# A change to a kernel

A Trainium2 kernel in Tile. Each change is traced through the code before it is run; then its result is given, and at the end why.

## The inputs

From the reference program:

~~~python
D_MODEL = 1024
BATCH = 1
SEQ = 1024
DEPTH = 1
FOX_HEADS = 8
FOX_HEAD_DIM = 64
FOX_WIDTH = FOX_HEADS * FOX_HEAD_DIM
RET_HEADS = 4
RET_HEAD_DIM = 128
RET_WIDTH = RET_HEADS * RET_HEAD_DIM
MIX_WIDTH = FOX_WIDTH + RET_WIDTH
D_FF = 4 * D_MODEL
Q_BLOCK = 128
RET_CHUNK = 128
ROPE_BASE = 10000.0
EPS = 1e-6
N_MOD = 6
IN_COLS = 4 * FOX_WIDTH + FOX_HEADS + 4 * RET_WIDTH
kernel_name = "hybrid_fox_retention_adaln_block"
_drawn_inputs = setup_inputs
def setup_inputs(seed: int = 0) -> dict:
    key = jax.random.key(seed)
    ks = jax.random.split(key, 16)
    nrm = jax.random.normal
    f32 = jnp.float32
    return {
        "x": nrm(ks[0], (BATCH, SEQ, D_MODEL), f32),
        "c": nrm(ks[1], (BATCH, D_MODEL), f32),
        "w_ada": nrm(ks[2], (DEPTH, D_MODEL, N_MOD * D_MODEL), f32) * (0.5 * D_MODEL ** -0.5),
        "b_ada": nrm(ks[3], (DEPTH, N_MOD * D_MODEL), f32) * 0.02,
        "w_in": nrm(ks[4], (DEPTH, D_MODEL, IN_COLS), f32) * D_MODEL ** -0.5,
        "b_forget": 2.0 + 0.5 * nrm(ks[5], (DEPTH, FOX_HEADS), f32),
        "q_norm_gain": 1.0 + 0.05 * nrm(ks[6], (DEPTH, FOX_HEAD_DIM), f32),
        "k_norm_gain": 1.0 + 0.05 * nrm(ks[7], (DEPTH, FOX_HEAD_DIM), f32),
        "fox_out_gain": 1.0 + 0.05 * nrm(ks[8], (DEPTH, FOX_HEADS, FOX_HEAD_DIM), f32),
        "ret_out_gain": 1.0 + 0.05 * nrm(ks[9], (DEPTH, RET_HEADS, RET_HEAD_DIM), f32),
        "w_out": nrm(ks[10], (DEPTH, MIX_WIDTH, D_MODEL), f32) * MIX_WIDTH ** -0.5,
        "w_mlp_in": nrm(ks[11], (DEPTH, D_MODEL, D_FF), f32) * D_MODEL ** -0.5,
        "w_mlp_out": nrm(ks[12], (DEPTH, D_FF, D_MODEL), f32) * D_FF ** -0.5,
    }
def setup_inputs(seed=0):
    import zlib
    import numpy as np
    out = dict(_drawn_inputs(seed))
    spreads = {}
    factors = {'b_forget': 2.821,
     'q_norm_gain': 8.0,
     'k_norm_gain': 8.0,
     'fox_out_gain': 8.0,
     'ret_out_gain': 8.0}
    for name, (base, spread) in spreads.items():
        noise = np.random.default_rng([zlib.crc32(name.encode()), seed]).standard_normal(out[name].shape)
        drawn = base * np.exp(spread * noise) if base else spread * noise
        out[name] = __import__('jax').numpy.asarray(drawn.astype(out[name].dtype))
    for name, factor in factors.items():
        out[name] = (out[name] * factor).astype(out[name].dtype)
    return out
~~~

## The kernel

This version passes the check below.

~~~python
import math
from contextlib import ExitStack
import numpy as np
import concourse.bass as bass
import concourse.tile as tile
from concourse import mybir
from concourse.masks import make_identity, make_upper_triangular
from concourse._compat import with_exitstack
F32 = mybir.dt.float32
F32R = mybir.dt.float32r
AF = mybir.ActivationFunctionType
ALU = mybir.AluOpType
AX = mybir.AxisListType
PSUM = bass.MemoryType.PSUM
DRAM = bass.MemoryType.DRAM
P = 128
S = 1024
D = 1024
NT = S // P
NK = D // P
FH, FD = 8, 64
RH, RD = 4, 128
FW = FH * FD
RW = RH * RD
DFF = 4 * D
EPS = 1e-6
OFF_FL = 4 * FW
OFF_R = OFF_FL + FH
CH = 512
NEG = -3.0e38
GAMMA = [1.0 - 2.0 ** (-5.0 - h) for h in range(RH)]
def _log1p_coefs(deg=10):
    k = np.arange(200)
    node = 0.5 + 0.5 * np.cos(np.pi * (k + 0.5) / 200)
    p = np.polynomial.chebyshev.Chebyshev.fit(node, np.log1p(node) / node, deg, domain=[0, 1])
    return [float(v) for v in p.convert(kind=np.polynomial.Polynomial).coef]
@with_exitstack
def tile_block(
    ctx: ExitStack,
    tc: tile.TileContext,
    x: bass.AP,
    c: bass.AP,
    w_ada: bass.AP,
    b_ada: bass.AP,
    w_in: bass.AP,
    b_forget: bass.AP,
    q_gain: bass.AP,
    k_gain: bass.AP,
    fox_gain: bass.AP,
    ret_gain: bass.AP,
    w_out: bass.AP,
    w_up: bass.AP,
    w_down: bass.AP,
    rope: bass.AP,
    rconst: bass.AP,
    out: bass.AP,
):
    nc = tc.nc
    V, A, G, T, Q = nc.vector, nc.scalar, nc.gpsimd, nc.tensor, nc.sync
    cp = ctx.enter_context(tc.tile_pool(name="cp", bufs=1))
    wp = ctx.enter_context(tc.tile_pool(name="wp", bufs=1))
    dp = ctx.enter_context(tc.tile_pool(name="dp", bufs=1, space=DRAM))
    def tagged(tag, bufs):
        def make(shape, name, dt=F32):
            return wp.tile(shape, dt, tag=tag, name=name, bufs=bufs)
        return make
    s8 = tagged("s8", 18)
    mr = tagged("mr", 2)
    f4 = tagged("f4", 5)
    raw = tagged("raw", 2)
    ra = tagged("ra", 1)
    t2 = tagged("t2", 3)
    r2 = tagged("r2", 4)
    def f32(ap):
        return ap.bitcast(F32)
    ident = cp.tile([P, P], F32, name="ident")
    make_identity(nc, ident)
    tri = cp.tile([P, P], F32, name="tri")
    G.memset(tri, 1.0)
    G.affine_select(out=tri, in_=tri, compare_op=ALU.is_ge, fill=0.0, base=0, pattern=[[1, P]], channel_multiplier=-1)
    sm = cp.tile([P, 210], F32, name="sm")
    used = [0]
    def cols(n):
        used[0] += n
        return sm[:, used[0] - n : used[0]]
    ones, mhalf, e_base, qkg, kgc, bfc = (cols(1) for _ in range(6))
    r_x, c_sb, c_act = cols(8), cols(8), cols(8)
    rc = cols(12)
    bT = cols(48)
    mcol = cols(48)
    st_a, st_b = [cols(8) for _ in range(2)], [cols(4) for _ in range(2)]
    V.memset(ones, 1.0)
    V.memset(mhalf, -0.5)
    V.memset(e_base, math.e)
    def mod(m, k):
        return mcol[:, 8 * m + k : 8 * m + k + 1]
    rows_d = dp.tile([4, D], F32, name="rows_d")
    z_d = dp.tile([FH, S], F32, name="z_d")
    lf_d = dp.tile([FH, S], F32, name="lf_d")
    nc_d = dp.tile([FH, S], F32, name="nc_d")
    gf_d = dp.tile([S, FW], F32, name="gf_d")
    mixr_d = dp.tile([NT // 2, P, 4 * CH], F32, name="mixr_d")
    def rsqrt_(ap, n):
        G.tensor_tensor(ap, ap, mhalf.to_broadcast([P, n]), op=ALU.pow)
    def split_w(raw_ap, h_ap, l_ap, eng=V):
        A.copy(h_ap, raw_ap)
        eng.tensor_tensor(l_ap, raw_ap, f32(h_ap), op=ALU.subtract)
    px = ctx.enter_context(tc.tile_pool(name="px", bufs=1, space=PSUM))
    p1 = ExitStack()
    pr_ = p1.enter_context(tc.tile_pool(name="pr", bufs=3, space=PSUM))
    pb = p1.enter_context(tc.tile_pool(name="pb", bufs=4, space=PSUM))
    def xbank(name):
        return px.tile([P, CH], F32, tag="x", name=name)
    def bank(name):
        return pb.tile([P, CH], F32, tag="b", name=name)
    def rbank(name):
        return pr_.tile([P, CH], F32, tag="r", name=name)
    wada_v = w_ada.rearrange("(p j) e -> p j e", j=8)
    x_v = x.rearrange("(g i p) d -> g p i d", i=2, p=P)
    win_v = w_in.rearrange("(k p) e -> p k e", p=P)
    Q.dma_start(c_sb, c.rearrange("(p j) -> p j", j=8))
    ada_m = {}
    def load_ada_m(k):
        ada_m[k] = s8([P, 8, 2, P], f"wam{k}")
        for m in range(2):
            Q.dma_start(ada_m[k][:, :, m, :], wada_v[:, :, m * D + k * P : m * D + (k + 1) * P])
    early = []
    bsb = t2([48, P], "bsb")
    Q.dma_start(bsb, b_ada.rearrange("(a p) -> a p", p=P))
    load_ada_m(0)
    xg = []
    for g in range(4):
        xg.append(s8([P, 2, D], f"x{g}"))
        for i in range(2):
            Q.dma_start(xg[g][:, i, :], x_v[g][:, i, :])
        if g == 1:
            wr = raw([P, 2, CH], "wr_first")
            Q.dma_start(wr, win_v[:, 0:2, OFF_R + 3 * RW : OFF_R + 4 * RW])
            early.append(wr)
            load_ada_m(1)
        if g == 2:
            load_ada_m(2)
    A.activation(c_act, c_sb, AF.Sigmoid)
    V.tensor_tensor(c_act, c_act, c_sb, op=ALU.mult)
    bps = xbank("bps")
    T.transpose(bps[:, :48], bsb, ident[:48, :48])
    V.tensor_copy(bT, bps[:, :48])
    for m in (1, 4):
        V.tensor_scalar(bT[:, 8 * m : 8 * m + 8], bT[:, 8 * m : 8 * m + 8], 1.0, None, op0=ALU.add)
    def ada_sum(w, n=8):
        for j in range(2):
            V.tensor_scalar(w[:, j], w[:, j], c_act[:, j : j + 1], None, op0=ALU.mult)
        for j in range(2, n):
            a = w[:, j % 2]
            V.scalar_tensor_tensor(a, w[:, j], c_act[:, j : j + 1], a, op0=ALU.mult, op1=ALU.add)
    def ada_cols(w, ms, k, n=8):
        ps = xbank(f"mps{ms[0]}_{k}")
        rows = [(0, ones), (1, ones)] + [(j, c_act[:, j : j + 1]) for j in range(n, 8)]
        for i, m in enumerate(ms):
            for r, (j, rhs) in enumerate(rows):
                T.matmul(ps[:, i : i + 1], w[:, j, i, :], rhs, start=(r == 0), stop=(r == len(rows) - 1))
        for i, m in enumerate(ms):
            V.tensor_tensor(mod(m, k), ps[:, i : i + 1], bT[:, 8 * m + k : 8 * m + k + 1], op=ALU.add)
    def ada_piece(m, k):
        w = ra([P, 8, 1, P], f"wa{m}_{k}")
        Q.dma_start(w[:, :, 0, :], wada_v[:, :, m * D + k * P : m * D + (k + 1) * P])
        ada_sum(w)
        ada_cols(w, [m], k)
    def norm_x(t):
        xt = xg[t // 2][:, t % 2, :]
        rr = r_x[:, t : t + 1]
        for n in range(2):
            sq = r2([P, CH], f"xsq{t}{n}")
            A.activation(sq, xt[:, n * CH : (n + 1) * CH], AF.Square, accum_out=st_a[n][:, t : t + 1])
        V.tensor_tensor(rr, st_a[0][:, t : t + 1], st_a[1][:, t : t + 1], op=ALU.add)
        V.tensor_scalar(rr, rr, 1.0 / D, EPS, op0=ALU.mult, op1=ALU.add)
        rsqrt_(rr, 1)
        V.tensor_scalar(xt, xt, rr, None, op0=ALU.mult)
    hT = {}
    def make_hT(k, t0, n):
        if k not in hT:
            hT[k] = s8([P, 2, S], f"hT{k}", F32R)
        ht = hT[k]
        tp = rbank(f"tp{k}_{t0}")[:, : n * P]
        for i in range(n):
            t = t0 + i
            T.transpose(tp[:, i * P : (i + 1) * P], xg[t // 2][:, t % 2, k * P : (k + 1) * P], ident)
        h32 = t2([P, CH], f"h32_{k}_{t0}")[:, : n * P]
        A.activation(h32, tp, AF.Identity, bias=mod(0, k), scale=mod(1, k))
        hs = slice(t0 * P, (t0 + n) * P)
        V.tensor_copy(ht[:, 0, hs], h32)
        G.tensor_tensor(ht[:, 1, hs], h32, f32(ht[:, 0, hs]), op=ALU.subtract)
    def load_win(k, col, name):
        wr = raw([P, 2, CH], f"wr_{name}_{k}")
        Q.dma_start(wr, win_v[:, k : k + 2, col : col + CH])
        return wr
    def proj_group(name, col, half, evac, hook=None, toks=None, leng=V):
        toks = toks or range(4 * half, 4 * half + 4)
        ps, wr = {}, None
        for k in range(NK):
            if hook:
                hook(k)
            if k % 2 == 0:
                wr = early.pop(0) if early else load_win(k, col, f"{name}{half}")
            ws = f4([P, 2, CH], f"ws_{name}{half}_{k}", F32R)
            split_w(wr[:, k % 2, :], ws[:, 0, :], ws[:, 1, :], leng)
            for n, t in enumerate(toks):
                if k == 0:
                    ps[t] = (bank if n < 4 else rbank)(f"pp_{name}_{t}")
                hh = hT[k][:, 0, t * P : (t + 1) * P]
                hl = hT[k][:, 1, t * P : (t + 1) * P]
                T.matmul(ps[t], hh, ws[:, 0, :], start=(k == 0), stop=False)
                T.matmul(ps[t], hh, ws[:, 1, :], start=False, stop=False)
                T.matmul(ps[t], hl, ws[:, 0, :], start=False, stop=(k == NK - 1))
        for t in toks:
            evac(t, ps[t])
    def proj_block(name, col, evac, hook=None):
        for half in range(2):
            proj_group(name, col, half, evac, hook)
    def copy_out(t, dst, src):
        if t % 2 == 0:
            A.copy(dst, src)
        else:
            V.tensor_copy(dst, src)
    nat = {}
    def nat_tile(name, t):
        if (name, t // 4) not in nat:
            nat[name, t // 4] = s8([P, 4, CH], f"{name}{t // 4}")
        return nat[name, t // 4][:, t % 4, :]
    fox = {}
    def fox_tile(name, n):
        if (name, n) not in fox:
            fox[name, n] = s8([P, 2, NT, P], f"{name}{n}")
        return fox[name, n]
    def fox_pair_of(name, pr):
        return fox[name, pr // 2][:, pr % 2]
    def evac_fox(name):
        def go(t, ps):
            if name != "fv":
                sq = t2([P, CH], f"sq_{name}{t}")
                A.activation(sq, ps, AF.Square)
            for n in range(2):
                d = fox_tile(name, n)[:, :, t, :]
                (A.copy if n == 0 else V.tensor_copy)(d, ps[:, n * 256 : (n + 1) * 256].rearrange("p (a d) -> p a d", d=P))
            if name == "fv":
                return
            st = st_a[t % 2]
            V.tensor_reduce(st, sq.rearrange("p (h d) -> p h d", d=FD), axis=AX.X, op=ALU.add)
            V.tensor_scalar(st, st, 1.0 / FD, EPS, op0=ALU.mult, op1=ALU.add)
            rsqrt_(st, FH)
            for n in range(2):
                d = fox_tile(name, n)[:, :, t, :].rearrange("p a (h d) -> p a h d", d=FD)
                r = st[:, 4 * n : 4 * n + 4].rearrange("p (a h) -> p a h", h=2).unsqueeze(3).to_broadcast([P, 2, 2, FD])
                G.tensor_tensor(d, d, r, op=ALU.mult)
        return go
    tabs = {}
    def evac_rope(name):
        def go(t, ps):
            d = nat_tile(name, t)
            if name == "rk":
                V.tensor_tensor(
                    d.rearrange("p (h d) -> p h d", d=RD),
                    ps.rearrange("p (h d) -> p h d", d=RD),
                    rc[:, 0:4].unsqueeze(2).to_broadcast([P, RH, RD]),
                    op=ALU.mult,
                )
            else:
                copy_out(t, d, ps)
            dv = d.rearrange("p (a d) -> p a d", d=64)
            ac = r2([P, 2 * RH, 64], f"ac_{name}{t}")
            as_ = r2([P, 2 * RH, 64], f"as_{name}{t}")
            cs = tabs["cs"]
            G.tensor_tensor(ac, dv, cs[:, t, 0:64].unsqueeze(1).to_broadcast([P, 2 * RH, 64]), op=ALU.mult)
            G.tensor_tensor(as_, dv, cs[:, t, 64:128].unsqueeze(1).to_broadcast([P, 2 * RH, 64]), op=ALU.mult)
            V.tensor_tensor(dv[:, 0::2, :], ac[:, 0::2, :], as_[:, 1::2, :], op=ALU.subtract)
            V.tensor_tensor(dv[:, 1::2, :], as_[:, 0::2, :], ac[:, 1::2, :], op=ALU.add)
        return go
    def load_gain(g):
        t = f4([P, CH], f"gain_{g.tensor.name}")
        Q.dma_start(t, g.partition_broadcast(P))
        return t
    def evac_rg(t, ps):
        d = nat_tile("gr", t)
        A.activation(d, ps, AF.Sigmoid)
        V.tensor_tensor(d, ps, d, op=ALU.mult)
        G.tensor_tensor(d, d, tabs["ret"], op=ALU.mult)
    def evac_og(t, ps):
        sg = t2([P, CH], f"sgf{t}")
        A.activation(sg, ps, AF.Sigmoid)
        G.tensor_tensor(sg, sg, tabs["fox"], op=ALU.mult)
        Q.dma_start(gf_d[t * P : (t + 1) * P, :], sg)
    def forget_logits():
        wfr = t2([P, NK, 40], "wfr")
        V.memset(wfr, 0.0)
        for o in (0, 32):
            Q.dma_start(wfr[:, :, o : o + FH], win_v[:, :, OFF_FL : OFF_FL + FH])
        wf = t2([P, NK, 40], "wf", F32R)
        V.tensor_copy(wf, wfr)
        V.tensor_tensor(wf[:, :, 32:40], wfr[:, :, 0:8], f32(wf[:, :, 0:8]), op=ALU.subtract)
        zz = s8([P, 2, S], "zz")
        z, zl = zz[:, 0, :], zz[:, 1, :]
        for half in range(2):
            fp = bank(f"fp{half}")
            hs = slice(half * CH, (half + 1) * CH)
            for k in range(NK):
                T.matmul(fp[:40, :], wf[:, k, :], hT[k][:, 0, hs], start=(k == 0), stop=False)
                T.matmul(fp[:40, :], wf[:, k, :], hT[k][:, 1, hs], start=False, stop=(k == NK - 1))
            A.copy(zl[:FH, hs], fp[32:40, :])
            V.scalar_tensor_tensor(z[:FH, hs], fp[:FH, :], bfc[:FH, :], zl[:FH, hs], op0=ALU.add, op1=ALU.add)
        Q.dma_start(z_d, z[:FH, :])
    def log_gates():
        W = S // 16
        zt = t2([P, 4, W], "zt")
        zz, e, p_, u = (zt[:, n, :] for n in range(4))
        Q.dma_start(zz, z_d.rearrange("h (a w) -> (h a) w", w=W))
        V.scalar_tensor_tensor(u, zz, -1.0, zz, op0=ALU.mult, op1=ALU.min)
        V.tensor_scalar(zz, zz, 0.0, None, op0=ALU.min)
        G.tensor_tensor(e, e_base.to_broadcast([P, W]), u, op=ALU.pow)
        co = _log1p_coefs()
        G.tensor_scalar(p_, e, co[-1], co[-2], op0=ALU.mult, op1=ALU.add)
        for a in reversed(co[:-2]):
            G.tensor_tensor(p_, p_, e, op=ALU.mult)
            G.tensor_scalar(p_, p_, a, None, op0=ALU.add)
        G.tensor_tensor(p_, p_, e, op=ALU.mult)
        G.tensor_tensor(p_, zz, p_, op=ALU.subtract)
        Q.dma_start(lf_d.rearrange("h (a w) -> (h a) w", w=W), p_)
    def forget_cumsum():
        cc = s8([P, 2, S], "cc")
        Q.dma_start(cc[:FH, 0, :], lf_d)
        V.tensor_tensor_scan(
            cc[:FH, 1, :], ones[:FH, :].to_broadcast([FH, S]), cc[:FH, 0, :], 0.0, op0=ALU.mult, op1=ALU.subtract
        )
        Q.dma_start(nc_d, cc[:FH, 1, :])
    mix_ret = {}
    def retention():
        st = None
        for ch in range(NT):
            q, k, v, gr = (nat[n, ch // 4][:, ch % 4, :] for n in ("rq", "rk", "rv", "gr"))
            hd = [slice(r * RD, (r + 1) * RD) for r in range(RH)]
            qp = rbank(f"rqp{ch}")
            for r in range(RH):
                T.transpose(qp[:, hd[r]], q[:, hd[r]], ident)
            qT = r2([P, CH], f"rqT{ch}")
            A.copy(qT, qp)
            yield
            kp = rbank(f"rkp{ch}")
            for r in range(RH):
                T.transpose(kp[:, hd[r]], k[:, hd[r]], ident)
            kT = r2([P, CH], f"rkT{ch}")
            A.copy(kT, kp)
            yield
            ip = rbank(f"rip{ch}")
            for r in range(RH):
                T.matmul(ip[:, hd[r]], kT[:, hd[r]], qT[:, hd[r]], start=True, stop=True)
            V.tensor_tensor(
                kT.rearrange("p (h d) -> p h d", d=P),
                ip.rearrange("p (h d) -> p h d", d=P),
                tri.unsqueeze(1).to_broadcast([P, RH, P]),
                op=ALU.mult,
            )
            yield
            op = rbank(f"rop{ch}")
            for r in range(RH):
                T.matmul(op[:, hd[r]], kT[:, hd[r]], v[:, hd[r]], start=True, stop=(ch == 0))
                if ch:
                    T.matmul(op[:, hd[r]], qT[:, hd[r]], st[:, hd[r]], start=False, stop=True)
            yield
            if ch + 1 < NT:
                up = rbank(f"rup{ch}")
                for r in range(RH):
                    T.matmul(up[:, hd[r]], k[:, hd[r]], v[:, hd[r]], start=True, stop=True)
                new = r2([P, CH], f"rst{ch}")
                gb = rc[:, 8:12].unsqueeze(2).to_broadcast([P, RH, P])
                nv, uv = new.rearrange("p (h d) -> p h d", d=P), up.rearrange("p (h d) -> p h d", d=P)
                if st is None:
                    V.tensor_tensor(nv, uv, gb, op=ALU.mult)
                else:
                    V.tensor_tensor(new, up, st, op=ALU.add)
                    G.tensor_tensor(nv, nv, gb, op=ALU.mult)
                st = new
            yield
            o = r2([P, CH], f"ro{ch}")
            A.activation(o, op, AF.Square)
            s = st_b[ch % 2]
            ov = o.rearrange("p (h d) -> p h d", d=P)
            V.tensor_reduce(s, ov, axis=AX.X, op=ALU.add)
            V.scalar_tensor_tensor(s, s, 1.0 / RD, rc[:, 4:8], op0=ALU.mult, op1=ALU.add)
            rsqrt_(s, RH)
            V.tensor_tensor(
                ov, op.rearrange("p (h d) -> p h d", d=P), s.unsqueeze(2).to_broadcast([P, RH, P]), op=ALU.mult
            )
            G.tensor_tensor(o, o, gr, op=ALU.mult)
            yield
            mp = rbank(f"rmp{ch}")
            for r in range(RH):
                T.transpose(mp[:, hd[r]], o[:, hd[r]], ident)
            if ch % 2 == 0:
                mix_ret[ch // 2] = mr([P, 2, 2, CH], f"mixr{ch // 2}", F32R)
            mx = mix_ret[ch // 2][:, ch % 2]
            A.copy(mx[:, 0, :], mp)
            V.tensor_tensor(mx[:, 1, :], mp, f32(mx[:, 0, :]), op=ALU.subtract)
            if ch % 2:
                Q.dma_start(mixr_d[ch // 2], f32(mix_ret[ch // 2].rearrange("p c m e -> p (c m e)")))
            yield
    ret = retention()
    pieces = [(m, k) for m in (2, 3, 4, 5) for k in range(NK)]
    tick = [0]
    def ada_hook(k):
        tick[0] += 1
        if pieces and tick[0] % 5 in (0, 2):
            ada_piece(*pieces.pop(0))
    def ret_hook(n):
        def go(k):
            ada_hook(k)
            for _ in range(n):
                next(ret, None)
        return go
    def first_hook(k):
        if k + 3 < NK:
            load_ada_m(k + 3)
        ada_sum(ada_m[k], 6)
        ada_cols(ada_m[k], [0, 1], k, 6)
        make_hT(k, 0, 4)
        if k == 0:
            norm_x(4)
            norm_x(5)
        make_hT(k, 4, 2)
    for t in range(4):
        norm_x(t)
    tabs["ret"] = load_gain(ret_gain)
    proj_group("rg", OFF_R + 3 * RW, 0, evac_rg, first_hook, range(6), G)
    norm_x(6)
    norm_x(7)
    proj_group("rg", OFF_R + 3 * RW, 1, evac_rg, lambda k: make_hT(k, 6, 2), range(6, 8))
    Q.dma_start(rc, rconst)
    for r in range(2):
        Q.dma_start(qkg[r * FD : (r + 1) * FD, :], q_gain.unsqueeze(1))
        Q.dma_start(kgc[r * FD : (r + 1) * FD, :], k_gain.unsqueeze(1))
    Q.dma_start(bfc[:FH, :], b_forget.unsqueeze(1))
    V.scalar_tensor_tensor(qkg, qkg, 1.0 / math.sqrt(FD), kgc, op0=ALU.mult, op1=ALU.mult)
    tabs["cs"] = f4([P, NT, P], "cs")
    Q.dma_start(tabs["cs"], rope.rearrange("(t p) e -> p t e", p=P))
    forget_logits()
    proj_group("rq", OFF_R, 0, evac_rope("rq"), ada_hook)
    log_gates()
    proj_group("rq", OFF_R, 1, evac_rope("rq"), ada_hook)
    forget_cumsum()
    proj_block("rk", OFF_R + RW, evac_rope("rk"), ada_hook)
    def evac_rv(t, ps):
        copy_out(t, nat_tile("rv", t), ps)
    proj_group("rv", OFF_R + 2 * RW, 0, evac_rv, ada_hook)
    proj_group("rv", OFF_R + 2 * RW, 1, evac_rv, ret_hook(2))
    proj_group("fq", 0, 0, evac_fox("fq"), ret_hook(2))
    proj_group("fq", 0, 1, evac_fox("fq"), ret_hook(1))
    proj_block("fk", FW, evac_fox("fk"), ret_hook(1))
    proj_group("fv", 2 * FW, 0, evac_fox("fv"), ret_hook(1))
    tabs["fox"] = load_gain(fox_gain)
    proj_group("fv", 2 * FW, 1, evac_fox("fv"), ret_hook(1))
    assert not pieces
    lo, hi = slice(0, 64), slice(64, 128)
    ROWS = ((lo, hi), (hi, lo))
    mix_fox = [None] * 4
    nm2 = [r_x, c_sb]
    den2 = [cols(16) for _ in range(2)]
    rr2 = [cols(8) for _ in range(2)]
    def prep_pair(pr):
        k32 = ra([P, S], f"k32_{pr}")
        for half in (1, 0):
            tp = xbank(f"ktp{pr}{half}")
            for i in range(4):
                T.transpose(tp[:, i * P : (i + 1) * P], fox_pair_of("fk", pr)[:, half * 4 + i, :], ident)
            V.tensor_copy(k32[:, half * CH : (half + 1) * CH], tp)
        kt = [s8([P, 2, S], f"kt{pr}{n}", F32R) for n in range(2)]
        for n, (own, oth) in enumerate(ROWS):
            A.copy(kt[n][own, 0, :], k32[own, :])
            V.tensor_copy(kt[n][oth, 0, :], k32[own, :])
            V.tensor_tensor(kt[n][own, 1, :], k32[own, :], f32(kt[n][own, 0, :]), op=ALU.subtract)
        yield kt
        q32 = ra([P, S], f"q32_{pr}")
        for half in (1, 0):
            tp = xbank(f"qtp{pr}{half}")
            for i in range(4):
                T.transpose(tp[:, i * P : (i + 1) * P], fox_pair_of("fq", pr)[:, half * 4 + i, :], ident)
            V.tensor_scalar(q32[:, half * CH : (half + 1) * CH], tp, qkg, None, op0=ALU.mult)
        qt = s8([P, 2, S], f"qt{pr}", F32R)
        wh = s8([P, 2, S], f"wh{pr}")
        for n in range(2):
            Q.dma_start(wh[:, n, :], nc_d[2 * pr + n, :].partition_broadcast(P))
        for n, (own, oth) in enumerate(ROWS):
            A.copy(qt[own, n, :], q32[own, :])
            V.tensor_tensor(qt[oth, n, :], q32[own, :], f32(qt[own, n, :]), op=ALU.subtract)
        yield qt, wh
    for n, m in enumerate((2, 5, 4, 3)):
        gp = rbank(f"gp{m}")
        T.transpose(gp[:8, :P], mcol[:, 8 * m : 8 * m + 8], ident)
        gs = t2([8, P], f"gs{m}")
        V.tensor_copy(gs, gp[:8, :P])
        Q.dma_start(rows_d[n, :].rearrange("(k p) -> k p", p=P), gs)
    def prep_all(pr):
        g = prep_pair(pr)
        kt = next(g)
        return kt, *next(g)
    proj_group("og", 3 * FW, 0, evac_og, ret_hook(1))
    first = prep_pair(0)
    ops = (next(first),)
    proj_group("og", 3 * FW, 1, evac_og, ret_hook(1))
    ops += next(first)
    assert next(ret, None) is None
    p1.close()
    p2 = ExitStack()
    pS = p2.enter_context(tc.tile_pool(name="pS", bufs=2, space=PSUM))
    pT = p2.enter_context(tc.tile_pool(name="pT", bufs=2, space=PSUM))
    pA = p2.enter_context(tc.tile_pool(name="pA", bufs=1, space=PSUM))
    def fox_scores(pr, n, i, ops, den, p):
        kt, qt, wh = ops
        own = ROWS[n][0]
        W = (i + 1) * P
        dg = slice(i * P, W)
        G.affine_select(
            out=wh[:, n, dg], in_=wh[:, n, dg], compare_op=ALU.is_ge, fill=NEG, base=0, pattern=[[-1, P]], channel_multiplier=1
        )
        sp = pS.tile([P, S], F32, tag="S", name=f"S{pr}{n}{i}")
        for c0 in range(0, W, CH):
            c_ = slice(c0, min(c0 + CH, W))
            T.matmul(sp[:, c_], qt[:, n, dg], kt[n][:, 0, c_], start=True, stop=False)
            T.matmul(sp[:, c_], qt[own, n, dg], kt[n][own, 1, c_], start=False, stop=True)
        mc = nm2[n][:, i : i + 1]
        V.tensor_tensor_reduce(p[:, :W], sp[:, :W], wh[:, n, :W], -1.0, 3.4e38, op0=ALU.add, op1=ALU.min, accum_out=mc)
        A.activation(p[:, :W], p[:, :W], AF.Exp, bias=mc, scale=-1.0, accum_out=den[:, 2 * i + n : 2 * i + n + 1])
    def fox_values(pr, n, g, ps, av, j):
        i0 = max(j - 4 * g, 0)
        cs_ = slice(i0 * P, CH)
        tp = pT.tile([P, CH], F32, tag="T", name=f"pt{pr}{n}{g}{j}")
        for i in range(i0, 4):
            T.transpose(tp[:, i * P : (i + 1) * P], ps[i][:, j * P : (j + 1) * P], ident)
        pt = r2([P, CH], f"pT{pr}{n}{g}{j}")
        (V.tensor_copy if j % 4 == 3 else A.copy)(pt[:, cs_], tp[:, cs_])
        own = ROWS[n][0]
        T.matmul(
            av[own, cs_],
            fox_pair_of("fv", pr)[:, j, n * FD : (n + 1) * FD],
            pt[:, cs_],
            start=(j == 0),
            stop=(j == 4 * g + 3),
        )
    def finish_half(pr, g, av, den):
        gt = raw([P, 4, P], f"gt{pr}{g}")
        Q.dma_start(
            gt, gf_d[4 * g * P : (4 * g + 4) * P, pr * P : (pr + 1) * P].rearrange("(t p) d -> p t d", p=P)
        )
        at = t2([P, CH], f"avT{pr}{g}")
        V.tensor_copy(at, av)
        nb = xbank(f"nb{pr}{g}")
        for i in range(4):
            T.transpose(nb[:, i * P : (i + 1) * P], at[:, i * P : (i + 1) * P], ident)
        o = t2([P, CH], f"o{pr}{g}")
        A.activation(o, nb, AF.Square)
        ov = o.rearrange("p (a d) -> p a d", d=FD)
        rr = rr2[g]
        dn = den[:, 8 * g : 8 * g + 8]
        V.tensor_reduce(rr, ov, axis=AX.X, op=ALU.add)
        V.scalar_tensor_tensor(dn, dn, EPS, dn, op0=ALU.mult, op1=ALU.mult)
        V.scalar_tensor_tensor(rr, rr, 1.0 / FD, dn, op0=ALU.mult, op1=ALU.add)
        rsqrt_(rr, 8)
        V.tensor_tensor(
            ov, nb.rearrange("p (a d) -> p a d", d=FD), rr.unsqueeze(2).to_broadcast([P, 8, FD]), op=ALU.mult
        )
        G.tensor_tensor(o, o, gt.rearrange("p t d -> p (t d)"), op=ALU.mult)
        if mix_fox[pr] is None:
            mix_fox[pr] = s8([P, 2, S], f"mixf{pr}", F32R)
        mx = mix_fox[pr]
        tp = xbank(f"mtp{pr}{g}")
        for i in range(4):
            T.transpose(tp[:, i * P : (i + 1) * P], o[:, i * P : (i + 1) * P], ident)
        hs = slice(g * CH, (g + 1) * CH)
        A.copy(mx[:, 0, hs], tp)
        V.tensor_tensor(mx[:, 1, hs], tp, f32(mx[:, 0, hs]), op=ALU.subtract)
    def reload_ret(g, make):
        mix_ret[g] = make([P, 2, 2, CH], f"mixr_{g}", F32R)
        Q.dma_start(f32(mix_ret[g].rearrange("p c m e -> p (c m e)")), mixr_d[g])
    x2 = []
    prev, ended, avs = None, [], {}
    for pr in range(4):
        den = den2[pr % 2]
        nxt = None
        for g in (1, 0):
            for n in range(2):
                if n == 0:
                    ps = [f4([P, S], f"p{pr}{g}{i}") for i in range(4)]
                else:
                    two = [mr([P, 2, S], f"pb{pr}{g}{i}") for i in range(1 + g)]
                    ps = [two[i // 2][:, i % 2, :] if g else two[0][:, i // 2, i % 2 * CH :] for i in range(4)]
                js = list(range(4 * prev[2] + 4)) if prev else []
                for q in range(4):
                    fox_scores(pr, n, 4 * g + 3 - q, ops, den, ps[3 - q])
                    for _ in range(len(js) // (4 - q)):
                        fox_values(*prev, js.pop(0))
                if prev and prev[1] == 1:
                    ended.append((prev[0], prev[2], prev[4], den2[prev[0] % 2]))
                elif ended:
                    finish_half(*ended.pop(0))
                if n == 0:
                    avs[pr, g] = pA.tile([P, CH], F32, tag="A", name=f"av{pr}{g}")
                prev = (pr, n, g, ps, avs[pr, g])
                if g == 0 and n == 0 and pr < 3:
                    nxt = prep_all(pr + 1)
                if (pr, g, n) == (3, 1, 1):
                    reload_ret(0, s8)
                    reload_ret(1, s8)
                    for gg in range(4):
                        x2.append(s8([P, 2, D], f"x2_{gg}"))
                        Q.dma_start(x2[gg], x_v[gg])
        ops = nxt
    for j in range(4):
        fox_values(*prev, j)
    last = (3, 0, avs[3, 0], den2[1])
    reload_ret(2, mr)
    reload_ret(3, mr)
    p2.close()
    p3 = ExitStack()
    pb3 = p3.enter_context(tc.tile_pool(name="pb3", bufs=7, space=PSUM))
    def bank3(name):
        return pb3.tile([P, CH], F32, tag="b3", name=name)
    gm = f4([P, D], "gm")
    Q.dma_start(gm, rows_d[0, :].partition_broadcast(P))
    wout_v = w_out.rearrange("(k p) e -> p k e", p=P)
    def x2_tok(t):
        return x2[t // 2][:, t % 2, :]
    def out_group(name, rows, nk, hf, toks, lhs, gate, hook=None, after=None, fold=False):
        ps = {}
        wr = None
        cs_ = slice(hf * CH, (hf + 1) * CH)
        for kk in range(nk):
            if hook:
                hook(kk)
            if kk % 2 == 0:
                wr = raw([P, 2, CH], f"wr_{name}_{kk}")
                Q.dma_start(wr, rows(kk, cs_))
            w = wr[:, kk % 2, :]
            if fold:
                G.tensor_tensor(w, w, gate[:, cs_], op=ALU.mult)
            ws = f4([P, 2, CH], f"ws_{name}_{kk}", F32R)
            split_w(w, ws[:, 0, :], ws[:, 1, :])
            for n, t in enumerate(toks):
                if kk == 0:
                    ps[t] = (bank3 if n < 7 else xbank)(f"po_{name}_{t}")
                lh, ll = lhs(kk, t)
                T.matmul(ps[t], lh, ws[:, 0, :], start=(kk == 0), stop=False)
                T.matmul(ps[t], lh, ws[:, 1, :], start=False, stop=False)
                T.matmul(ps[t], ll, ws[:, 0, :], start=False, stop=(kk == nk - 1))
        for t in toks:
            xs = x2_tok(t)[:, cs_]
            if fold:
                V.tensor_tensor(xs, ps[t], xs, op=ALU.add)
            else:
                tmp = t2([P, CH], f"ga{name}{t}")
                V.tensor_tensor(tmp, ps[t], gate[:, cs_], op=ALU.mult)
                G.tensor_tensor(xs, tmp, xs, op=ALU.add)
            if after:
                after(t)
    def mix_lhs(kk, t):
        if kk < 4:
            m = mix_ret[t // 2][:, t % 2]
            return m[:, 0, kk * P : (kk + 1) * P], m[:, 1, kk * P : (kk + 1) * P]
        m = mix_fox[kk - 4]
        return m[:, 0, t * P : (t + 1) * P], m[:, 1, t * P : (t + 1) * P]
    def wout_rows(kk, cs_):
        k = (kk + 4) % 8
        return wout_v[:, k : k + 2, cs_]
    h2 = {}
    tab = []
    def load_tab():
        for n in (2, 3):
            for hf in range(2):
                t = r2([P, CH], f"tab{n}{hf}")
                Q.dma_start(t, rows_d[n, hf * CH : (hf + 1) * CH].partition_broadcast(P))
                tab.append(t)
    def make_h2(t):
        half, i = t // 4, t % 4
        xt = x2_tok(t)
        rr = r_x[:, t : t + 1]
        A.activation(ra([P, D], f"x2sq{t}"), xt, AF.Square, accum_out=rr)
        V.tensor_scalar(rr, rr, 1.0 / D, EPS, op0=ALU.mult, op1=ALU.add)
        rsqrt_(rr, 1)
        for kq in range(2):
            cs_ = slice(kq * CH, (kq + 1) * CH)
            xr = t2([P, CH], f"xr{t}{kq}")
            V.scalar_tensor_tensor(xr, xt[:, cs_], rr, tab[kq], op0=ALU.mult, op1=ALU.mult)
            G.tensor_tensor(xr, xr, tab[2 + kq], op=ALU.add)
            for part in range(2):
                if (half, kq, part) not in h2:
                    h2[half, kq, part] = s8([P, 4, CH], f"h2_{half}{kq}{part}", F32R)
            tp = bank3(f"h2p{t}{kq}")
            for k in range(4):
                T.transpose(tp[:, k * P : (k + 1) * P], xr[:, k * P : (k + 1) * P], ident)
            hh, hl = (h2[half, kq, part][:, :, i * P : (i + 1) * P] for part in range(2))
            tv = tp.rearrange("p (k t) -> p k t", k=4)
            A.copy(hh, tv)
            V.tensor_tensor(hl, tv, f32(hh), op=ALU.subtract)
    allt = list(range(NT))
    LO, HI = allt[:5], allt[5:]
    def finish_hook(kk):
        if kk == 0:
            finish_half(*last)
            load_tab()
    def h2_hook(kk):
        if kk < 5:
            make_h2(kk)
    out_group("woA0", wout_rows, NK, 0, LO, mix_lhs, gm, finish_hook)
    out_group("woA1", wout_rows, NK, 1, LO, mix_lhs, gm)
    out_group("woB0", wout_rows, NK, 0, HI, mix_lhs, gm, h2_hook)
    out_group("woB1", wout_rows, NK, 1, HI, mix_lhs, gm)
    gf = f4([P, D], "gf")
    Q.dma_start(gf, rows_d[1, :].partition_broadcast(P))
    wup_v = w_up.rearrange("(k p) e -> p k e", p=P)
    wdn_v = w_down.rearrange("(k p) e -> p k e", p=P)
    NQ, FPQ = 4, DFF // P // 4
    def load_up(f, third=False):
        wr = raw([P, NK, P], f"wu{f}")
        Q.dma_start(wr, wup_v[:, :, f * P : (f + 1) * P])
        if third:
            w = mr([P, 2, NK, P], f"wu3_{f}", F32R)
            wh, wl = w[:, 0], w[:, 1]
        else:
            wh = f4([P, NK, P], f"wuh{f}", F32R)
            wl = f4([P, NK, P], f"wul{f}", F32R)
        split_w(wr, wh, wl)
        return wh, wl
    def up(f, half, w, u):
        wh, wl = w
        ps = bank3(f"up{f}{half}")
        for k in range(NK):
            hh, hl = (h2[half, k // 4, part][:, k % 4, :] for part in range(2))
            T.matmul(ps, wh[:, k, :], hh, start=(k == 0), stop=False)
            T.matmul(ps, wh[:, k, :], hl, start=False, stop=False)
            T.matmul(ps, wl[:, k, :], hh, start=False, stop=(k == NK - 1))
        hs = slice(half * CH, (half + 1) * CH)
        rl = t2([P, CH], f"rl{f}{half}")
        A.activation(rl, ps, AF.Relu)
        V.scalar_tensor_tensor(rl, ps, 0.0, rl, op0=ALU.max, op1=ALU.mult)
        A.copy(u[:, 0, hs], rl)
        G.tensor_tensor(u[:, 1, hs], rl, f32(u[:, 0, hs]), op=ALU.subtract)
    for q in range(NQ):
        us = [(s8 if ff < 6 else mr)([P, 2, S], f"u{q}_{ff}", F32R) for ff in range(FPQ)]
        def u_lhs(kk, t, us=us):
            return us[kk][:, 0, t * P : (t + 1) * P], us[kk][:, 1, t * P : (t + 1) * P]
        def down_rows(kk, cs_, q=q):
            return wdn_v[:, q * FPQ + kk : q * FPQ + kk + 2, cs_]
        steps = [(0, 1, 2), (3, 4), (5, 6), (7,)] if q == 0 else [(f,) for f in range(FPQ)]
        for fs in steps:
            ws = [load_up(q * FPQ + f, n == 2) for n, f in enumerate(fs)]
            for half in range(2):
                for n, f in enumerate(fs):
                    up(q * FPQ + f, half, ws[n], us[f])
                if q == 0 and fs[0] == 0 and half == 0:
                    for t in HI:
                        make_h2(t)
        for hf in range(2):
            def done(t, hf=hf):
                if q == NQ - 1:
                    cs_ = slice(hf * CH, (hf + 1) * CH)
                    Q.dma_start(out[t * P : (t + 1) * P, cs_], x2_tok(t)[:, cs_])
            out_group(f"dn{q}{hf}", down_rows, FPQ, hf, allt, u_lhs, gf, after=done, fold=True)
    p3.close()
_INS = [
    "x", "c", "w_ada", "b_ada", "w_in", "b_forget", "q_norm_gain", "k_norm_gain",
    "fox_out_gain", "ret_out_gain", "w_out", "w_mlp_in", "w_mlp_out",
]
def _shape_constants():
    pos = np.arange(S, dtype=np.float32)
    inv = np.power(np.float32(10000.0), -np.arange(0, RD, 2, dtype=np.float32) / np.float32(RD)).astype(np.float32)
    ang = (pos[:, None] * inv[None, :]).astype(np.float32).astype(np.float64)
    rope = np.concatenate([np.cos(ang), np.sin(ang)], axis=1).astype(np.float32)
    n = np.arange(P, dtype=np.float64)[:, None]
    gam = np.array(GAMMA)[None, :]
    rconst = np.concatenate([RD**-0.5 * gam ** -(n + 1.0), EPS * gam ** (-2.0 * (n + 1.0)), gam**P + 0 * n], axis=1).astype(np.float32)
    return rope, rconst
def kernel(**inputs):
    import concourse.bacc as _bacc
    import concourse.tile as _tile
    from concourse.bass_utils import run_bass_kernel_spmd as _run
    nc = _bacc.Bacc("TRN2", target_bir_lowering=False, num_devices=1)
    arrays, args = {}, []
    def add(name, a):
        a = np.ascontiguousarray(a)
        arrays[f"in_{name}_dram"] = a
        args.append(nc.dram_tensor(f"in_{name}_dram", a.shape, mybir.dt.from_np(a.dtype), kind="ExternalInput").ap())
    for name in _INS:
        a = np.asarray(inputs[name])[0]
        if name in ("fox_out_gain", "ret_out_gain"):
            a = a.reshape(-1)
        add(name, a)
    rope, rconst = _shape_constants()
    add("rope", rope)
    add("rconst", rconst)
    args.append(nc.dram_tensor("out_0_dram", (S, D), F32, kind="ExternalOutput").ap())
    with _tile.TileContext(nc, schedule_with_timeline_sim=True) as tc:
        tile_block(tc, *args)
    r = _run(nc, [arrays], core_ids=[0])
    return r.results[0]["out_0_dram"].reshape(1, S, D)
~~~

## The check

Each version is built for the chip and then run in the instruction-level simulator with its race detector on. The run must end, and the outputs must be finite and agree with the reference within bounds. A version can fail by a data race, a semaphore race, a deadlock, NaN or inf, wrong values, a read of memory that it has not written, or a refusal by the build. The simulator fills memory that was never written with NaN and refuses most reads of bytes that still belong to an earlier tile. Tile gives a tile its slot at its first write; tiles of one tag take their slots in the order in which the code first writes them, while other ready work may be reordered; a deadlock over slots is found when the kernel is built.

## Change 1, to the kernel above

~~~diff
--- before.py
+++ after.py
@@ -463,6 +463,7 @@
     nm2 = [r_x, c_sb]
     den2 = [cols(16) for _ in range(2)]
     rr2 = [cols(8) for _ in range(2)]
+    gt2 = {}
     def prep_pair(pr):
         k32 = ra([P, S], f"k32_{pr}")
         for half in (1, 0):
@@ -508,9 +509,9 @@
     assert next(ret, None) is None
     p1.close()
     p2 = ExitStack()
+    pT = ctx.enter_context(tc.tile_pool(name="pT", bufs=2, space=PSUM))
+    pA = ctx.enter_context(tc.tile_pool(name="pA", bufs=1, space=PSUM))
     pS = p2.enter_context(tc.tile_pool(name="pS", bufs=2, space=PSUM))
-    pT = p2.enter_context(tc.tile_pool(name="pT", bufs=2, space=PSUM))
-    pA = p2.enter_context(tc.tile_pool(name="pA", bufs=1, space=PSUM))
     def fox_scores(pr, n, i, ops, den, p):
         kt, qt, wh = ops
         own = ROWS[n][0]
@@ -544,10 +545,10 @@
             stop=(j == 4 * g + 3),
         )
     def finish_half(pr, g, av, den):
-        gt = raw([P, 4, P], f"gt{pr}{g}")
-        Q.dma_start(
-            gt, gf_d[4 * g * P : (4 * g + 4) * P, pr * P : (pr + 1) * P].rearrange("(t p) d -> p t d", p=P)
-        )
+        if g:
+            gt2[pr] = raw([P, NT, P], f"gt{pr}")
+            Q.dma_start(gt2[pr], gf_d[:, pr * P : (pr + 1) * P].rearrange("(t p) d -> p t d", p=P))
+        gt = gt2[pr][:, 4 * g : 4 * g + 4, :]
         at = t2([P, CH], f"avT{pr}{g}")
         V.tensor_copy(at, av)
         nb = xbank(f"nb{pr}{g}")
@@ -618,9 +619,11 @@
     reload_ret(3, mr)
     p2.close()
     p3 = ExitStack()
-    pb3 = p3.enter_context(tc.tile_pool(name="pb3", bufs=7, space=PSUM))
+    pb3 = p3.enter_context(tc.tile_pool(name="pb3", bufs=4, space=PSUM))
+    banks = [(pb3, "b3")] * 4 + [(pT, "T")] * 2 + [(pA, "A"), (px, "x")]
     def bank3(name):
-        return pb3.tile([P, CH], F32, tag="b3", name=name)
+        banks.append(banks.pop(0))
+        return banks[-1][0].tile([P, CH], F32, tag=banks[-1][1], name=name)
     gm = f4([P, D], "gm")
     Q.dma_start(gm, rows_d[0, :].partition_broadcast(P))
     wout_v = w_out.rearrange("(k p) e -> p k e", p=P)
@@ -643,7 +646,7 @@
             split_w(w, ws[:, 0, :], ws[:, 1, :])
             for n, t in enumerate(toks):
                 if kk == 0:
-                    ps[t] = (bank3 if n < 7 else xbank)(f"po_{name}_{t}")
+                    ps[t] = bank3(f"po_{name}_{t}")
                 lh, ll = lhs(kk, t)
                 T.matmul(ps[t], lh, ws[:, 0, :], start=(kk == 0), stop=False)
                 T.matmul(ps[t], lh, ws[:, 1, :], start=False, stop=False)
~~~

### Trace

1. The diff, hunk by hunk.
 - `gt2 = {}`: a Python dict, no memory.
 - `pT` (2 banks) and `pA` (1 bank) move from `p2` to `ctx` and are entered before `pS`.
 - `finish_half`: one `raw` tile `[P, NT, P]` per `pr`, loaded at `g == 1` from all rows of `gf_d`, and sliced for both halves.
 - `pb3` drops from 7 to 4 buffers; `banks` is a rotation of eight entries over tags `b3`, `T`, `A`, `x`; `bank3` takes the next entry.
 - `out_group`: every accumulator comes from `bank3`.

2. Does PSUM still fit, and do the pools close in stack order? Each `[P, S]` F32 tile of `pS` is 4096 B, two banks, so `pS` holds 4. Phase two is px 1 + pT 2 + pA 1 + pS 4 = 8. `p2.close()` frees `pS`, the last one entered; `pb3` then takes 4, again 8 in all. The Trainium skill (PSUM page) gives 8 banks of 2 KiB per partition. It fits, and `p3` closes before `ctx`.

3. Is the merged gate tile right? `NT*P*4` = 4096 B, equal to `raw`'s `[P, 2, CH]`. `rearrange("(t p) d -> p t d")` gives t = 8, and `gt2[pr][:, 4*g : 4*g+4, :]` selects the same tokens as the old load. All rows of `gf_d` are written by `evac_og` over both `og` halves before the pair loop, and Tile tracks that DRAM dependency. The key must exist at g = 0: `ended` gains (0,1) in trip (0,0,0) and it is finished in (0,0,1); (0,0) is finished in (1,1,1). So g = 1 always precedes g = 0, and the last call (3,0) finds `gt2[3]` from trip (3,0,1). The slice reshaped by `gt.rearrange("p t d -> p (t d)")` is contiguous, 512 elements. Two raw slots carry gt0, gt1, gt2, gt3 in turn, each with its reads finished by work that needs no further `raw` tile. This closes.

4. Does `pA` collide with the last `av`? `finish_half(*last)` reads `avs[3, 0]` in the hook at kk = 0 of `woA0`. The next `A` tile comes from `bank3` during `woA1`, and must wait for the `V.tensor_copy(at, av)` read. That copy needs a `t2` slot and nothing from `woA1`. The `x` tiles of that call, `nb` and `mtp`, also precede the first `x` from the rotation. Closed.

5. The rotation, run by hand, with entries 0-3 = b3, 4-5 = T, 6 = A, 7 = x.
 - `woA0`, LO = tokens 0..4: entries 0,1,2,3,4, that is b3 ×4 and T.
 - `woA1`, tokens 0..4: entries 5,6,7,0,1, that is T, A, x, b3, b3.
 - `woA1` needs b3 twice more; these wait for the evacuation of `woA0`'s tokens, which come earlier and do not depend on `woA1`. Fine.
 - `woB0`, kk = 0: `h2_hook` runs first, `make_h2(0)` takes entries 2,3. Then HI = tokens 5,6,7 take entries 4,5,6: T, T, A.
 - kk = 1: `make_h2(1)` takes 7,0 (x, b3).
 - kk = 2: `make_h2(2)` takes 1,2 (b3, b3).
 - kk = 3: `make_h2(3)` takes 3 (b3) and 4 (T).
 - kk = 4: `make_h2(4)` takes 5 (T) and 6 (A).

6. Question: can `h2p31`, `h2p40` and `h2p41` get their banks? Tag T has 2 buffers, both held by the accumulators of tokens 5 and 6 of `woB0`; tag A has 1, held by token 7. These accumulators live from kk = 0 to the evacuation after kk = 7. So the three transposed tiles must wait for that evacuation. By itself this need not be fatal: the matmuls for kk = 3..7 read `mix_lhs` and weights, not `h2`, so they can run ahead of the waiting transposes.

7. The evacuation is then followed. With `fold=False` it is `tmp = t2([P, CH], f"ga{name}{t}")`, then `V.tensor_tensor(tmp, ps[t], gate[:, cs_], op=ALU.mult)`. This needs a slot of tag `t2`, which has 3 buffers (`t2 = tagged("t2", 3)`). The first writes of that tag in code order are xr00, xr01, ..., xr30, xr31, xr40, xr41, then ga for token 5. Each xr is `t2([P, CH], f"xr{t}{kq}")`, written by `V.scalar_tensor_tensor` and last read by the four `T.transpose(tp[...], xr[...], ident)`.

8. Are the three slots really held?
 - xr30 transposes into a b3 bank, which short-lived tiles release, so xr30 goes free.
 - xr31 is released only once `h2p31` is written, which needs a T slot.
 - xr40 needs a T slot for `h2p40`.
 - xr41 needs the A slot for `h2p41`.
 All three T and A slots are held by tokens 5, 6, 7 of `woB0`. The write of ga for token 5 comes after xr41 in tag order and needs one of xr31, xr40, xr41 released. Each of those needs an accumulator evacuated, and the first evacuation is that ga write itself. The circle closes.

9. Can reordering break it? First writes of one tag keep the code's order, so ga for token 5 cannot overtake xr41. Running the remaining matmuls early frees nothing, because only the V multiply reads the accumulators. Nor can another bank substitute, since each tile's tag is fixed by the rotation. In the earlier version the three accumulators took 3 of 7 interchangeable `b3` slots, leaving four for the h2 tiles, so no xr ever waited for a `woB0` evacuation.

10. The later places, briefly. Each `dn` group uses all eight entries once, with `fold=True`, so no `t2` tile sits in its evacuation. `up` writes `rl` into `t2` only after its own bank is full. No further cycle shows there, and bank sharing between tags is guarded by tile releases, so a race has no footing.

11. Forecast: the gate merge and the PSUM space hold. The rotation hands `make_h2(3)` and `make_h2(4)` the banks held by `woB0`'s accumulators, while three waiting `xr` tiles fill `t2` and block the evacuation. This depends on no timing, so the build should find a deadlock over slots.

Verdict before the run: it deadlocks (chance of passing: 4 in 100).

### Result

The version deadlocked.

~~~text
DeadlockException: Deadlock detected!
Tile h2p31_6129 (needed by I-6130, InstMatmult from kernel.py::698) is waiting for a slot of tag 'T' of pool 'pT' (bufs=2); all of that tag's slots are held by po_woB0_5_6026, po_woB0_6_6030.
Tile gawoB05_6228 (needed by I-6229, InstTensorTensor from kernel.py::660) is waiting for a slot of tag 't2' of pool 'wp' (bufs=3); all of that tag's slots are held by xr31_6126, xr40_6152, xr41_6164.
Tile h2p41_6169 (needed by I-6170, InstMatmult from kernel.py::698) is waiting for a slot of tag 'A' of pool 'pA' (bufs=1); all of that tag's slots are held by po_woB0_7_6034.
Tile wul1_6372 (needed by I-6374, InstTensorTensor from kernel.py::107) is waiting for a slot of tag 'f4' of pool 'wp' (bufs=5); all of that tag's slots are held by gf_6353, gm_5617, wuh0_6365, wuh1_6371, wul0_6366.
Tile wu4_6638 (needed by I-6639, InstDMACopy from kernel.py::723) is waiting for a slot of tag 'raw' of pool 'wp' (bufs=2); all of that tag's slots are held by wu1_6369, wu3_6632.
If the tiles on a line above must be live at the same time, raise bufs= for their tag or give some of them another tag.
  line 800, in kernel: with _tile.TileContext(nc, schedule_with_timeline_sim=True) as tc:
~~~

## Trying a fix

Step 8 found it: `po_woB0_5`, `po_woB0_6` hold `T`'s two slots and `po_woB0_7` holds `A`, so `h2p31` and `h2p41` wait; `xr31`, `xr40`, `xr41` fill `t2`, stopping `gawoB05`. The `f4` and `raw` waits sit downstream.

~~~diff
--- before.py
+++ after.py
@@ -694,5 +694,5 @@
                 if (half, kq, part) not in h2:
                     h2[half, kq, part] = s8([P, 4, CH], f"h2_{half}{kq}{part}", F32R)
-            tp = bank3(f"h2p{t}{kq}")
+            tp = pb3.tile([P, CH], F32, tag="b3", name=f"h2p{t}{kq}")
             for k in range(4):
                 T.transpose(tp[:, k * P : (k + 1) * P], xr[:, k * P : (k + 1) * P], ident)
~~~

With `make_h2` outside the rotation, `woB0` takes entries 2, 3, 4: two `b3` and one `T`. Two `b3` slots stay for the `h2p` tiles, so every `xr` is released before the evacuation. `woB1` takes `T`, `A`, `x`; the first three `up` tiles take `b3`, leaving one slot, and their evacuation needs no later `h2p`. PSUM stays at 8 banks. The remaining risk is a fault in the longer-lived gate tile or pools that the deadlock hid. Chance of passing: 89 in 100.

The patched version passed the check.

The run confirms that `make_h2` on `b3` alone breaks the circle, and that the longer-lived gate tile and the moved pools pass with it; the patched version was not run on a chip. The patch cures the fault. It gives up the rotation for the `h2p` tiles: two `b3` slots remain for them in `woB0`, where the original left four. The same line serves the later `make_h2` call. No run tested the gate merge alone.

## Why change 1 failed

The rule that decides the case comes from the check's description of Tile and from the message: a tile waits for a slot of its own tag, and first writes of one tag keep code order. Short-lived tiles must therefore not wait on tags whose slots are all held by accumulators while the sources of those waiting tiles fill another tag in which the accumulators' evacuation comes later. Sharing a tag with such accumulators is safe while a slot stays free, as `b3` shows in the patched version. In the original kernel the three accumulators took three of seven `b3` slots and left four.

On a chip. The build stops while the instructions are being ordered, so no program exists and nothing reaches a chip.

The trace in hindsight. The trace's forecast was right, and by the real cause: steps 5 to 9 decided it and they hold. Step 3's argument about `raw` holds for gt3 too: its last read is in `finish_half(*last)`, which the hook calls before the first `wr` of `woA0` and which needs no further `raw` tile. The patched version leaves gt3 in `raw` and passed.

To carry over. When one interchangeable PSUM tag is split into a rotation over small tags, run the rotation by hand and find each short-lived tile whose tag has all its slots held by accumulators, and check that the sources of the waiting tiles do not fill the tag that the evacuation of those accumulators needs.
